# Splitting layer 0's first modulation shift between the Vector engine and the Tensor engine

A Trainium2 kernel in raw Bass, reviewed for correctness before it was run.

## The reference

~~~python
import math
import jax, jax.numpy as jnp
from jax import lax
import numpy as np
D_MODEL = 1024
BATCH = 1
SEQ = 512
DEPTH = 2
N_HEADS = D_MODEL // 128
HEAD_DIM = 64
ATTN_W = N_HEADS * 2 * HEAD_DIM
CONV_CH = D_MODEL
CONV_K = 31
D_FF = ((8 * D_MODEL // 3 + 255) // 256) * 256
NUM_BUCKETS = 32
MAX_DISTANCE = 128
Q_BLOCK = 128
N_BRANCH = 2
MIX_IN = 3 * ATTN_W + 2 * CONV_CH + N_BRANCH * D_MODEL
N_MOD = 9
EPS = 1e-6
kernel_name = "hybrid_diffattn_conformer_conv_macaron_adaln"
def rms_norm(x, g):
    xf = x.astype(jnp.float32)
    y = xf * lax.rsqrt(jnp.mean(xf * xf, axis=-1, keepdims=True) + EPS)
    return (y * g.astype(jnp.float32)).astype(x.dtype)
def layer_norm(x, g, b):
    xf = x.astype(jnp.float32)
    mu = jnp.mean(xf, axis=-1, keepdims=True)
    xc = xf - mu
    y = xc * lax.rsqrt(jnp.mean(xc * xc, axis=-1, keepdims=True) + EPS)
    return (y * g.astype(jnp.float32) + b.astype(jnp.float32)).astype(x.dtype)
def modulate(h, shift, scale):
    return h * (1 + scale[:, None, :]) + shift[:, None, :]
def swiglu(h, w_in, w_out):
    g, u = jnp.split(h @ w_in, 2, axis=-1)
    return (jax.nn.silu(g) * u) @ w_out
def t5_bucket(dist):
    n = jnp.maximum(dist, 0)
    max_exact = NUM_BUCKETS // 2
    nf = jnp.maximum(n, 1).astype(jnp.float32)
    large = max_exact + (jnp.log(nf / max_exact) / math.log(MAX_DISTANCE / max_exact)
                         * (NUM_BUCKETS - max_exact)).astype(jnp.int32)
    large = jnp.minimum(large, NUM_BUCKETS - 1)
    return jnp.where(n < max_exact, n, large)
def diff_attention(q, k, v, lam, rel_bias):
    B, S = q.shape[0], q.shape[1]
    nb = S // Q_BLOCK
    qb = q.reshape(B, nb, Q_BLOCK, N_HEADS, 2, HEAD_DIM).swapaxes(0, 1)
    kpos = jnp.arange(S)
    scale = HEAD_DIM ** -0.5
    table = rel_bias.astype(jnp.float32)
    neg = jnp.finfo(jnp.float32).min
    def block(args):
        qblk, i = args
        qpos = i * Q_BLOCK + jnp.arange(Q_BLOCK)
        dist = qpos[:, None] - kpos[None, :]
        bias = jnp.take(table, t5_bucket(dist), axis=1)
        s = jnp.einsum('bqhmd,bkhmd->bhmqk', qblk, k).astype(jnp.float32) * scale
        s = s + bias[None, :, None]
        s = jnp.where(dist >= 0, s, neg)
        p = jax.nn.softmax(s, axis=-1)
        w = p[:, :, 0] - lam * p[:, :, 1]
        return jnp.einsum('bhqk,bkhe->bqhe', w.astype(v.dtype), v)
    o = lax.map(block, (qb, jnp.arange(nb)))
    return o.swapaxes(0, 1).reshape(B, S, N_HEADS, 2 * HEAD_DIM)
def conformer_conv(u, w_dw, b_dw, ln_g, ln_b, w_out):
    a, g = jnp.split(u, 2, axis=-1)
    z = a * jax.nn.sigmoid(g)
    z = lax.conv_general_dilated(z, w_dw[:, None, :], window_strides=(1,),
                                 padding=[(CONV_K - 1, 0)],
                                 dimension_numbers=('NWC', 'WIO', 'NWC'),
                                 feature_group_count=CONV_CH) + b_dw
    z = jax.nn.silu(layer_norm(z, ln_g, ln_b))
    return z @ w_out
def setup_inputs(seed: int = 0) -> dict:
    key = jax.random.key(seed)
    ks = jax.random.split(key, 32)
    def nrm(k, shape, scale):
        return jax.random.normal(k, shape, jnp.float32) * scale
    def gain(k, shape):
        return 1.0 + 0.05 * jax.random.normal(k, shape, jnp.float32)
    L, D = DEPTH, D_MODEL
    return {
        "x": nrm(ks[0], (BATCH, SEQ, D), 1.0),
        "c": nrm(ks[1], (BATCH, D), 1.0),
        "ffn1_norm": gain(ks[2], (L, D)),
        "ffn1_w_in": nrm(ks[3], (L, D, 2 * D_FF), D ** -0.5),
        "ffn1_w_out": nrm(ks[4], (L, D_FF, D), D_FF ** -0.5),
        "mix_norm": gain(ks[5], (L, D)),
        "w_mix_in": nrm(ks[6], (L, D, MIX_IN), D ** -0.5),
        "lambda_q1": nrm(ks[7], (L, HEAD_DIM), 0.1),
        "lambda_k1": nrm(ks[8], (L, HEAD_DIM), 0.1),
        "lambda_q2": nrm(ks[9], (L, HEAD_DIM), 0.1),
        "lambda_k2": nrm(ks[10], (L, HEAD_DIM), 0.1),
        "subln_gain": gain(ks[11], (L, 2 * HEAD_DIM)),
        "w_attn_branch": nrm(ks[12], (L, ATTN_W, D), ATTN_W ** -0.5),
        "conv_dw": nrm(ks[13], (L, CONV_K, CONV_CH), CONV_K ** -0.5),
        "conv_dw_bias": nrm(ks[14], (L, CONV_CH), 0.02),
        "conv_ln_gain": gain(ks[15], (L, CONV_CH)),
        "conv_ln_bias": nrm(ks[16], (L, CONV_CH), 0.02),
        "w_conv_branch": nrm(ks[17], (L, CONV_CH, D), CONV_CH ** -0.5),
        "w_mix_out": nrm(ks[18], (L, D, D), D ** -0.5),
        "ffn2_norm": gain(ks[19], (L, D)),
        "ffn2_w_in": nrm(ks[20], (L, D, 2 * D_FF), D ** -0.5),
        "ffn2_w_out": nrm(ks[21], (L, D_FF, D), D_FF ** -0.5),
        "ada_w": nrm(ks[22], (L, D, N_MOD * D), 0.5 * D ** -0.5),
        "ada_b": nrm(ks[23], (L, N_MOD * D), 0.02),
        "rel_bias": nrm(ks[24], (N_HEADS, NUM_BUCKETS), 0.5),
        "final_norm": gain(ks[25], (D,)),
    }
def reference(x, c, ffn1_norm, ffn1_w_in, ffn1_w_out, mix_norm, w_mix_in,
              lambda_q1, lambda_k1, lambda_q2, lambda_k2, subln_gain,
              w_attn_branch, conv_dw, conv_dw_bias, conv_ln_gain, conv_ln_bias,
              w_conv_branch, w_mix_out, ffn2_norm, ffn2_w_in, ffn2_w_out,
              ada_w, ada_b, rel_bias, final_norm):
    B, S, _ = x.shape
    c_act = jax.nn.silu(c)
    for l in range(DEPTH):
        lam_init = 0.8 - 0.6 * math.exp(-0.3 * l)
        mod = c_act @ ada_w[l] + ada_b[l]
        sh1, sc1, g1, sh2, sc2, g2, sh3, sc3, g3 = jnp.split(mod, N_MOD, axis=-1)
        h = modulate(rms_norm(x, ffn1_norm[l]), sh1, sc1)
        x = x + 0.5 * g1[:, None, :] * swiglu(h, ffn1_w_in[l], ffn1_w_out[l])
        h = modulate(rms_norm(x, mix_norm[l]), sh2, sc2)
        proj = h @ w_mix_in[l]
        q, k, v, u, gates = jnp.split(
            proj, [ATTN_W, 2 * ATTN_W, 3 * ATTN_W, 3 * ATTN_W + 2 * CONV_CH], axis=-1)
        q = q.reshape(B, S, N_HEADS, 2, HEAD_DIM)
        k = k.reshape(B, S, N_HEADS, 2, HEAD_DIM)
        v = v.reshape(B, S, N_HEADS, 2 * HEAD_DIM)
        lam = (jnp.exp(jnp.sum(lambda_q1[l].astype(jnp.float32) * lambda_k1[l].astype(jnp.float32)))
               - jnp.exp(jnp.sum(lambda_q2[l].astype(jnp.float32) * lambda_k2[l].astype(jnp.float32)))
               + lam_init)
        o = diff_attention(q, k, v, lam, rel_bias)
        o = rms_norm(o, subln_gain[l]) * (1 - lam_init)
        y_attn = o.reshape(B, S, ATTN_W) @ w_attn_branch[l]
        y_conv = conformer_conv(u, conv_dw[l], conv_dw_bias[l], conv_ln_gain[l],
                                conv_ln_bias[l], w_conv_branch[l])
        ga, gb = jnp.split(gates, N_BRANCH, axis=-1)
        merged = jax.nn.sigmoid(ga) * y_attn + jax.nn.sigmoid(gb) * y_conv
        x = x + g2[:, None, :] * (merged @ w_mix_out[l])
        h = modulate(rms_norm(x, ffn2_norm[l]), sh3, sc3)
        x = x + 0.5 * g3[:, None, :] * swiglu(h, ffn2_w_in[l], ffn2_w_out[l])
    return rms_norm(x, final_norm)
_drawn_inputs = setup_inputs
def setup_inputs(seed=0):
    import zlib
    import numpy as np
    out = dict(_drawn_inputs(seed))
    spreads = {}
    factors = {'ffn1_norm': 5.051,
     'mix_norm': 4.316,
     'lambda_q1': 5.259,
     'lambda_k1': 59.56,
     'lambda_q2': 8.0,
     'lambda_k2': 8.0,
     'subln_gain': 6.356,
     'conv_dw_bias': 8.0,
     'conv_ln_gain': 6.245,
     'conv_ln_bias': 28.801,
     'ffn2_norm': 5.474}
    for name, (base, spread) in spreads.items():
        noise = np.random.default_rng([zlib.crc32(name.encode()), seed]).standard_normal(out[name].shape)
        drawn = base * np.exp(spread * noise) if base else spread * noise
        out[name] = __import__('jax').numpy.asarray(drawn.astype(out[name].dtype))
    for name, factor in factors.items():
        out[name] = (out[name] * factor).astype(out[name].dtype)
    return out
~~~

## The kernel before

This version passed the check below.

Parts that the change does not touch are left out, as marked.

~~~python
import math
from contextlib import ExitStack
import numpy as np
import concourse.bass as bass
from concourse import mybir
from concourse.bass import ds
F32 = mybir.dt.float32
F32R = mybir.dt.float32r
ACT = mybir.ActivationFunctionType
AX = mybir.AxisListType
ALU = mybir.AluOpType
P = 128
D = 1024
TOK = 512
DEPTH = 2
HEADS = D // 128
HD = 64
CK = 31
PADL = CK - 1
FF = ((8 * D // 3 + 255) // 256) * 256
BUCKETS = 32
MAXDIST = 128
EPS = 1e-6
FAR = 3.0e38
KT = D // P
FT = FF // P
QB = TOK // P
NMOD = 9
CHUNKS_IN = (3, 2)
CHUNKS_OUT = 4
CHUNK_SEQ = dict(ffn1_in=0, ffn1_out=3, ffn2_in=7)
GROUP = 6
GROUP_STEPS = ((0, 1), (2, 3), (4, 5), (6, 7), (), ())
PEELED = 3
OUT_STEPS = ((0, 1), (2, 3), (4, 5), (6, 7), (), ())
OUTG = (8, 8, 6)
assert sum(OUTG) == FT and DEPTH == 2 and PEELED + CHUNKS_IN[0] * GROUP <= FT
PH_PAIRS = dict(ffn1_in=FT, ffn1_out=12, mix=3 * HEADS, gb=KT // 2, ab=KT // 2, brb=KT // 2, mo=KT // 2, ffn2_in=FT, ffn2_out=12)
PH_USES = dict(ffn1_in=FT, ffn1_out=KT // 2, mix=3 * HEADS, gb=KT // 2, ab=KT // 2, brb=KT // 2, mo=KT // 2, ffn2_in=FT, ffn2_out=KT // 2)
def starts(sizes):
    out, at = {}, 0
    for name, n in sizes.items():
        out[name] = at
        at += n
    return out, at
PAIR0, PAIRS = starts(PH_PAIRS)
USE0, USES = starts(PH_USES)
AUXN = 3 + 2
AUX_NORM = (0, 1, AUXN - 1)
AUX_MEAN, AUX_VAR = 2, 3
RSN = 3 + 1
RS_NORM = (0, 1, RSN - 1)
RS_VAR = 2
UNITS = 3 * KT + KT
UNIT_NORM = (0, KT, UNITS - KT)
UNIT_LN = 2 * KT
ZERO_FFN1, ZERO_CONV, ZERO_LN, ZERO_MO, ZERO_FFN2, ZEROS = 1, 2, 3, 4, 5, 5
LN_MEAN, LN_VAR = 2, 4
ENTRY_SPLITS = {2: 0, 3: 1}
LN_SQUARES = {(3, 0): (0, 1, 2, 3), (3, 1): (4, 5), (4, 0): (6, 7)}
LN_UNITS = {(4, 1): (0,), (5, 0): (1, 2), (5, 1): (3,), (6, 0): (4, 5), (6, 1): (6,), (7, 0): (7,)}
LAST_TAPS = {(0, 0): (0, 6), (0, 1): (6, 12), (1, 0): (12, 18), (1, 1): (18, 23), (2, 0): (23, 29), (2, 1): (29, CK)}
PC_NORM = (0, 8, 16)
PC_DWB, PC_LNG, PC_LNB, PC_SUB, PC_ADA = 24, 32, 40, 48, 49
PC = PC_ADA + NMOD * KT
DVE_TAPS = CK
# ... lines 67 to 81 left out
def build(nc, a, onehot, out):
    ctx = ExitStack()
    names = {}
    def sem(name):
        if name not in names:
            names[name] = ctx.enter_context(nc.semaphore(name))
# ... lines 88 to 96 left out
    KB = 1024
    X = at("x_res", [P, KT, TOK], F32)
    h0 = place[0]
    HHI = at("h_hi", [P, KT, TOK], F32R)
    HLO = at("h_lo", [P, KT, TOK], F32R)
# ... lines 102 to 106 left out
    SQ = at("squares", [P, TOK], F32)
    SSUM = at("running_sum", [P, TOK], F32)
    RSTD = at("rstd", [P, TOK], F32)
    t0 = place[0]
    T = [at(f"scaled{i}", [P, TOK], F32) for i in range(2)]
    JUNK = [at(f"row_junk{i}", [P, D], F32, t0 + i * 4 * KB) for i in range(2)]
    F = [at(f"full{i}", [P, TOK], F32) for i in range(2)]
# ... lines 114 to 117 left out
    ACC = at("ada_acc", [P, D], F32)
    OT = at("o_t", [P, TOK], F32)
    ACCT = at("ada_acc_turned", [P, D], F32, raw_at)
    RED = at("ada_group_sums", [P, D // 32], F32)
    SELG = at("group_select", [P, P], F32)
    BT = at("bias_tile", [P, TOK], F32)
    ident = at("ident", [P, P], F32)
    invd = at("inv_d", [P, P], F32)
    PT = at("params", [P, DEPTH * PC], F32)
    PT2 = at("params2", [P, 2 * KT], F32)
    CA = at("c_act", [P, KT], F32)
    MODC = at("modulation", [P, DEPTH * NMOD * KT], F32)
    AC = at("norm_scale", [P, 3, KT], F32)
    GC = at("gates", [P, 3, KT], F32)
# ... lines 132 to 134 left out
    SHP = at("shift_parts", [P, 3, KT, 2], F32R)
    wshift = at("w_shift", [P, 2], F32)
    CW = at("conv_taps", [P, DEPTH * HEADS, CK], F32)
# ... lines 138 to 152 left out
    SHI = at("s_hi", [P, FT, TOK], F32R, r0)
    SLO = at("s_lo", [P, FT, TOK], F32R, r0 + FT * TOK * 4)
    AOHI = at("ao_hi", [P, KT, TOK], F32R, r0)
    AOLO = at("ao_lo", [P, KT, TOK], F32R, r0 + 16 * KB)
    C = at("conv", [P, KT, TOK], F32, r0 + 32 * KB)
    CHI = at("conv_hi", [P, KT, TOK], F32R, r0 + 32 * KB)
    GA = at("gate_a", [P, KT, TOK], F32, r0 + 48 * KB)
    MHI = at("merged_hi", [P, KT, TOK], F32R, r0 + 48 * KB)
    MLO = at("merged_lo", [P, KT, TOK], F32R, r0)
    ph = r0 + 64 * KB
    QHI = at("q_hi", [P, TOK], F32R, ph)
    KHI = at("k_hi", [P, TOK], F32R, ph + 2 * KB)
    QLO = at("q_lo", [P, TOK], F32R, raw_at)
    KLO = at("k_lo", [P, TOK], F32R, raw_at + 2 * KB)
    VT = at("v_t", [P, TOK], F32, ph + 4 * KB)
    V = at("v", [P, QB, P], F32, ph + 6 * KB)
    WT = at("weights_t", [P, QB, TOK], F32, ph + 8 * KB)
    GB = at("gate_b", [P, KT, TOK], F32, ph)
    CLO = at("conv_lo", [P, KT, TOK], F32R, ph + 16 * KB)
    PR = [[at(f"probs{par}_{m}", [P, (3 + par) * P], F32, ph + 16 * KB + par * 3 * KB + m * (3 + par) * 512)
           for m in range(2)] for par in range(2)]
    z0 = ph + 23 * KB
    Z = at("glu", [P, TOK + 32], F32, z0)
    CAB = [at(f"conv_part{i}", [P, TOK], F32, z0 + 2176 + 2 * KB * i) for i in range(2)]
    whi_next = [at(f"w_hi_next{s}", [P, 8, P], F32R, r0 + 64 * KB + s * 4 * KB) for s in range(2)]
    wlo_next = [at(f"w_lo_next{s}", [P, 8, P], F32R, r0 + 72 * KB + s * 4 * KB) for s in range(2)]
    ADA0 = at("ada_first", [P, KT, 2 * D], F32, r0)
    XS = at("x_rows", [P, QB, D], F32, r0 + 64 * KB)
    s0 = r0 + 80 * KB
    PV = [at(f"param_rows{l}", [P, P], F32, s0 + 512 * l) for l in range(DEPTH)]
    PV2 = at("param_rows2", [P, P], F32, s0 + 1024)
    OH = at("onehot_sb", [P, TOK + P], F32, s0 + 1536)
    TBR = at("table_rows", [P, BUCKETS], F32, s0 + 4096)
    TB = at("table_t", [P, HEADS], F32, s0 + 4224)
    TBX = at("table_wide", [P, HEADS, P // HEADS], F32, s0 + 4256)
    LV = at("lambda_rows", [P, DEPTH, 4, HD], F32, s0 + 8352)
    ACC0 = at("ada_acc_first", [P, 2 * D], F32, raw_at)
    BR = at("bias_row", [P, TOK + P], F32, s0 + 12448)
    CWR = at("tap_rows", [P, DEPTH, D], F32, h0)
    YO = at("y_rows", [P, QB, D], F32, h0)
    yroot = at("y_root", [P, QB], F32)
    yrstd = at("y_rstd", [P, QB], F32)
    bank = [ctx.enter_context(nc.psum_tensor(f"bank{i}", [P, TOK], F32)) for i in range(8)]
    G = bank[0:2]
    S = bank[2:4]
    TP = bank[4:6]
    O = bank[6]
    AUX = bank[7]
    def flat(t):
        return t[:, :, :].rearrange("p k t -> p (k t)")
    def tile(view, j, width=TOK):
        return view[:, ds(j * width, width)]
    X2, C2, GA2, GB2 = flat(X), flat(C), flat(GA), flat(GB)
    SHI2, SLO2, MHI2, MLO2 = flat(SHI), flat(SLO), flat(MHI), flat(MLO)
    AOHI2, AOLO2, CW2 = flat(AOHI), flat(AOLO), flat(CW)
    HHI2, HLO2 = flat(HHI), flat(HLO)
    BD = nc.dram_tensor("bias_rows", [HEADS + 1, P * (TOK + P)], F32, kind="Internal")
    w_in = [a["ffn1_w_in"].rearrange("l (k p) f -> p (l k) f", p=P), a["ffn2_w_in"].rearrange("l (k p) f -> p (l k) f", p=P)]
    w_out = [a["ffn1_w_out"].rearrange("l (k p) f -> p (l k) f", p=P), a["ffn2_w_out"].rearrange("l (k p) f -> p (l k) f", p=P)]
    w_mix = a["w_mix_in"].rearrange("l (k p) f -> p (l k) f", p=P)
    w_ab = a["w_attn_branch"].rearrange("l (k p) f -> p (l k) f", p=P)
    w_cb = a["w_conv_branch"].rearrange("l (k p) f -> p (l k) f", p=P)
    w_mo = a["w_mix_out"].rearrange("l (k p) f -> p (l k) f", p=P)
    w_ada = a["ada_w"].rearrange("l (k p) f -> p (l k) f", p=P)
# ... lines 217 to 230 left out
    def _(sp):
# ... lines 232 to 236 left out
        for k in range(KT):
            sp.dma_start(ADA0[:, k, D:2 * D], w_ada[:, k, D:2 * D]).then_inc(sem(f"ada0_scale{k}"), 16)
        for t in range(QB):
            sp.dma_start(XS[:, t, :], a["x"][0, t * P:(t + 1) * P, :]).then_inc(sem(f"x_in{t}"), 16)
        for s in range(2):
            sp.dma_start(raw[s][:, :, :], cols(w_in[0], 0, KT, s * FF)).then_inc(w_raw[s], 16)
        for k in range(KT):
            sp.dma_start(ADA0[:, k, 0:D], w_ada[:, k, 0:D]).then_inc(sem(f"ada0_shift{k}"), 16)
        for l in range(DEPTH):
            pair = l * PAIRS
# ... lines 247 to 270 left out
    def _(pool):
        pool.memset(ident[:, :], 0.0).then_inc(sem("ident0"), 1)
        pool.memset(invd[:, :], 1.0 / D).then_inc(sem("consts"), 1)
        pool.memset(eps[:, :], EPS).then_inc(sem("consts"), 1)
        pool.memset(minus_half[:, :], -0.5).then_inc(sem("minus_half"), 1)
        pool.wait_ge(sem("ident0"), 1)
        pool.affine_select(out=ident[:, :], in_=ident[:, :], compare_op=ALU.not_equal, fill=1.0, base=0,
                           pattern=[[-1, P]], channel_multiplier=1).then_inc(sem("consts"), 1)
        pool.wait_ge(w_raw[1], 16)
        for l in range(DEPTH):
            for n, name in enumerate(("lambda_q1", "lambda_k1", "lambda_q2", "lambda_k2")):
                pool.dma_start(LV[:, l, n, :], bass.AP(a[name].tensor, l * HD, [[0, P], [1, HD]]))\
                    .then_inc(sem("lambda_in"), 16)
        pool.wait_ge(sem("minus_half"), 1)
        pool.wait_ge(sem("row_var"), 1)
        pool.tensor_tensor(row_rstd[:, :], row_var[:, :], minus_half[:, :].to_broadcast([P, QB]), ALU.pow)\
            .then_inc(sem("row_rstd"), 1)
        def ada_chunk(layer, m, seq):
            for k in range(KT):
                if k < 4:
                    pool.wait_ge(sem("acc_parts"), seq)
                else:
                    pool.wait_ge(sem("ada_step"), seq * KT + (k - 3))
                pool.dma_start(ada_raw[k % 4][:, :], w_ada[:, ds(layer * KT + k, 1), ds(m * D, D)].rearrange("p o f -> p (o f)"))\
                    .then_inc(sem(f"ada_in{k % 4}"), 16)
        pool.wait_ge(sem("ada0_step"), 2 * KT)
        pool.wait_ge(sem("br_copied"), 2)
        for c in range(HEADS):
            src = BD[0, :]
            pool.dma_start(bass.AP(src.tensor, src.offset + c * (P // HEADS) * (TOK + P),
                                   [[P * (TOK + P), HEADS], [TOK + P, P // HEADS], [1, TOK + P]]), BR[:, :]).then_inc(sem("br_out"), 16)
        pool.wait_ge(sem("lam_dots"), 2 * DEPTH)
        pool.wait_ge(sem("br_out"), 16 * HEADS)
        pool.wait_ge(sem("mod_summed"), 1)
        for l in range(DEPTH):
            with pool.Fori(0, CHUNKS_IN[0]) as g:
                ada_chunk(l, g + 2, l * NMOD + g)
            with pool.Fori(0, CHUNKS_OUT) as g:
                ada_chunk(l, g + (2 + CHUNKS_IN[0]), l * NMOD + CHUNK_SEQ["ffn1_out"] + g)
            with pool.Fori(0, HEADS) as h:
                pool.wait_ge(sem("o_var"), l * HEADS + 1 + h)
                pool.tensor_tensor(orstd[:, :], ovar[:, :], minus_half[:, :].to_broadcast([P, QB]), ALU.pow)\
                    .then_inc(sem("o_rstd"), 1)
            if l + 1 < DEPTH:
                with pool.Fori(0, CHUNKS_IN[1]) as g:
                    pool.wait_ge(acc_read[1], l * USES + USE0["mo"])
                    ada_chunk(l + 1, g, l * NMOD + CHUNK_SEQ["ffn2_in"] + g)
        for i in range(4):
            pool.wait_ge(sem(f"ada_in{i}"), (DEPTH * NMOD - CHUNKS_IN[1]) * (KT // 4) * 16)
    @block.scalar
    def _(act):
# ... lines 322 to 341 left out
        def norm_units(l, k, pair):
            first = l == 0 and k == 0
            if first:
                act.wait_ge(sem("modc_ready"), 1)
            else:
                root(l * AUXN + AUX_NORM[k], l * UNITS + UNIT_NORM[k])
# ... lines 348 to 376 left out
        act.wait_ge(sem("pt_ready"), 1)
        act.activation(CA[:, :], PT2[:, KT:2 * KT], ACT.Silu).then_inc(sem("ca_ready"), 1)
        for l in range(DEPTH):
            for r, n, src in param_rows(l):
# ... lines 381 to 601 left out
    def _(dve):
# ... lines 603 to 625 left out
        def unit_lo(u, b, lo, hi, shift=None):
# ... lines 627 to 629 left out
            else:
                ins = dve.scalar_tensor_tensor(out=lo, in0=T[b][:, :], scalar=shift, in1=hi.bitcast(F32),
                                               op0=ALU.add, op1=ALU.subtract)
            ins.then_inc(sem("unit_lo"), 1)
        def unit_rest(u, b, lo, hi):
            dve.wait_ge(sem("unit_hi"), u + 1)
# ... lines 636 to 697 left out
        def update_x(pair, slot, bank_use, t, k, j):
            dve.wait_ge(w_used[slot], pair + 1)
            dve.scalar_tensor_tensor(out=tile(X2, j), in0=G[t][:, :], scalar=GC[:, k, ds(j, 1)], in1=tile(X2, j),
                                     op0=ALU.mult, op1=ALU.add).then_inc(acc_read[t], 1)
        def add_square(n8, j):
            dve.wait_ge(sem("sq_ready"), n8 + j + 1)
            dve.wait_ge(sem("ssum_add"), n8 + j)
            dve.tensor_tensor(SSUM[:, :], SSUM[:, :], SQ[:, :], ALU.add).then_inc(sem("ssum_add"), 1)
        def ada_step(seq, k):
            n = seq * KT + k
            dve.wait_ge(sem(f"ada_in{k % 4}"), (seq * (KT // 4) + (k // 4 + 1)) * 16)
            if k == 0:
                dve.wait_ge(sem("acc_parts"), seq)
                ins = dve.tensor_scalar(ACC[:, :], ada_raw[0][:, :], CA[:, 0:1], None, ALU.mult)
            else:
                dve.wait_ge(sem("ada_step"), n)
                ins = dve.scalar_tensor_tensor(out=ACC[:, :], in0=ada_raw[k % 4][:, :], scalar=CA[:, k:k + 1],
                                               in1=ACC[:, :], op0=ALU.mult, op1=ALU.add)
            ins.then_inc(sem("ada_step"), 1)
        def chunk_parts(seq):
            dve.wait_ge(sem("ada_step"), (seq + 1) * KT)
            dve.transpose(ACCT[:, :], ACC[:, :]).then_inc(sem("acc_turned"), 1)
            dve.wait_ge(sem("acc_turned"), seq + 1)
            dve.wait_ge(sem("mod_summed"), seq + 1)
            dve.tensor_reduce(RED[:, :], ACCT[:, :].rearrange("p (b r) -> p b r", r=32), AX.X, ALU.add)\
                .then_inc(sem("acc_parts"), 1)
        def first_parts(part, n):
            dve.wait_ge(sem("ada0_step"), (n + 1) * KT)
            dve.transpose(ACC[:, :], ACC0[:, part * D:(part + 1) * D]).then_inc(sem("first_turned"), 1)
            dve.wait_ge(sem("first_turned"), n + 1)
            dve.wait_ge(sem("scale0_summed"), n)
            dve.tensor_reduce(RED[:, :], ACC[:, :].rearrange("p (b r) -> p b r", r=32), AX.X, ALU.add)\
                .then_inc(sem("first_parts"), 1)
        def quarter_columns(c0):
            for q in range(4):
                quarter = slice(q * 32, (q + 1) * 32)
                ins = dve.tensor_tensor(MODC[quarter, c0:c0 + KT], O[quarter, q:D // 32:4],
                                        PT[quarter, PC_ADA + c0:PC_ADA + c0 + KT], ALU.add)
            return ins
        def chunk_columns(layer, hc, turn):
            dve.wait_ge(sem("mod_summed"), turn + 1)
            for q in range(4):
                quarter = slice(q * 32, (q + 1) * 32)
                ins = dve.tensor_tensor(MODC[quarter, ds(layer * (NMOD * KT) + hc * 4, KT)], O[quarter, q:D // 32:4],
                                        PT[quarter, ds(layer * PC + PC_ADA + hc * 4, KT)], ALU.add)
            ins.then_inc(sem("modc_ready"), 1)
        def scale_columns(l, k):
            return dve.scalar_tensor_tensor(out=AC[:, k, :], in0=MODC[:, ds(l * (NMOD * KT) + (3 * k + 1) * KT, KT)],
                                            scalar=1.0, in1=PT[:, ds(l * PC + PC_NORM[k], KT)], op0=ALU.add, op1=ALU.mult)
# ... lines 747 to 755 left out
        for q in range(4):
            quarter = slice(q * 32, (q + 1) * 32)
            ins = dve.tensor_copy(SELG[quarter, :].rearrange("r (q c) -> r q c", c=32),
                                  ident[quarter, q * 32:(q + 1) * 32].unsqueeze(1).to_broadcast([32, 4, 32]))
        ins.then_inc(sem("selg"), 1)
        def bias_table():
            dve.wait_ge(sem("tbp_ready"), 1)
# ... lines 763 to 767 left out
        def first_step(part, name, k):
            acc, cut = ACC0[:, part * D:(part + 1) * D], slice(part * D, (part + 1) * D)
            dve.wait_ge(sem(f"ada0_{name}{k}"), 16)
            if k == 0:
                dve.tensor_scalar(acc, ADA0[:, 0, cut], CA[:, 0:1], None, ALU.mult).then_inc(sem("ada0_step"), 1)
                return
            dve.wait_ge(sem("ada0_step"), (1 - part) * KT + k)
            dve.scalar_tensor_tensor(out=acc, in0=ADA0[:, k, cut], scalar=CA[:, k:k + 1], in1=acc,
                                     op0=ALU.mult, op1=ALU.add).then_inc(sem("ada0_step"), 1)
        dve.wait_ge(sem("ca_ready"), 1)
        for k in range(KT):
            first_step(1, "scale", k)
            if k == 1:
                bias_table()
        first_parts(1, 0)
        for l in range(DEPTH):
            dve.wait_ge(sem("ptp_ready"), l + 2)
            dve.tensor_copy(PT[:, l * PC:(l + 1) * PC], TP[l][:, 0:PC]).then_inc(sem("pt_ready"), 1)
        dve.wait_ge(sem("pt_ready"), 1 + DEPTH)
        dve.wait_ge(sem("scale0_summed"), 1)
        quarter_columns(KT).then_inc(sem("scale0_ready"), 1)
        dve.wait_ge(sem("scale0_ready"), 1)
        scale_columns(0, 0).then_inc(sem("ac_ready"), 1)
        dve.wait_ge(sem("ac_ready"), 1)
        w_lo_part(0, 0)
        plain_lo(0, 0)
        plain_lo(0, 1)
        w_lo_part(0, 1)
        for j in range(2, KT):
            plain_lo(0, j)
        for k in range(KT):
            first_step(0, "shift", k)
        first_parts(0, 1)
        norm_begin(0, 0)
        dve.wait_ge(sem("mod_summed"), 1)
        quarter_columns(0).then_inc(sem("modc_ready"), 1)
        dve.wait_ge(sem("modc_ready"), 1)
        shift_columns(0, 0)
        for l in range(DEPTH):
            for w in range(2):
                n_in, n_out = f"ffn{w + 1}_in", f"ffn{w + 1}_out"
                norm_units(l, 2 * w, l * PAIRS + PAIR0[n_in], (1.0, 1.0))
                if l == 0 and w == 0:
                    dve.wait_ge(sem("lambda_in"), 16 * 4 * DEPTH)
                    for m in range(DEPTH):
                        for n in range(2):
                            dve.tensor_tensor_reduce(LV[:, m, 2 * n, :], LV[:, m, 2 * n, :], LV[:, m, 2 * n + 1, :], 1.0, 0.0,
                                                     ALU.mult, ALU.add, lam_dot[:, 2 * m + n:2 * m + n + 1]).then_inc(sem("lam_dots"), 1)
                f = l * 2 + w
                dve.wait_ge(sem("shift_read"), 2 * (l * 3 + 2 * w + 1))
                dve.tensor_scalar(F[1][:, :], F[1][:, :], wshift[:, 0:1], None, ALU.add).then_inc(sem("first_gate"), 1)
                dve.wait_ge(sem("first_gate"), f + 1)
                dve.wait_ge(sem("g_tanh"), f * FT + 1)
                dve.scalar_tensor_tensor(out=T[1][:, :], in0=T[0][:, :], scalar=1.0, in1=F[1][:, :],
                                         op0=ALU.add, op1=ALU.mult).then_inc(sem("first_t"), 1)
                w_lo_part(l * PAIRS + PAIR0[n_in] + 2, 0)
                dve.wait_ge(sem("first_t"), f + 1)
                dve.scalar_tensor_tensor(out=F[0][:, :], in0=SQ[:, :], scalar=wshift[:, 1:2], in1=T[1][:, :],
                                         op0=ALU.add, op1=ALU.mult).then_inc(sem("first_s"), 1)
                dve.wait_ge(sem("s_hi"), f * FT + 1)
                dve.tensor_tensor(SLO[:, 0, :], F[0][:, :], SHI[:, 0, :].bitcast(F32), ALU.subtract).then_inc(sem("s_lo"), 1)
                def ffn_tile(i, seq=0, steps=(), split=True, banks=G):
# ... lines 830 to 835 left out
                    dve.scalar_tensor_tensor(out=T[1][:, :], in0=T[0][:, :], scalar=1.0, in1=banks[0][:, :],
                                             op0=ALU.add, op1=ALU.mult).then_inc(acc_read[0], 1)
                    for k in steps[:1]:
                        ada_step(seq, k)
# ... lines 840 to 874 left out
                if w and chunks:
                    dve.wait_ge(sem("modc_ready"), (l + 1) * NMOD + 1)
                    scale_columns(l + 1, 0).then_inc(sem("ac_ready"), 1)
                    shift_columns(l + 1, 0)
                    dve.wait_ge(sem("ac_ready"), l * 3 + 4)
                if w == 0:
                    dve.wait_ge(sem("modc_ready"), l * NMOD + CHUNKS_IN[0] + 1)
                    scale_columns(l, 1)
                    gate_columns(l, 0).then_inc(sem("ac_ready"), 1)
# ... lines 884 to 919 left out
                norm_units(l, 1, l * PAIRS + PAIR0["mix"], (-HD ** -0.5, 1.0))
                dve.wait_ge(sem("modc_ready"), l * NMOD + CHUNKS_IN[0] + CHUNKS_OUT + 1)
                scale_columns(l, 2)
                for k in (1, 2):
# ... lines 924 to 929 left out
                def taps(h, lo, hi):
                    q = l * HEADS + h
                    for t in range(lo, hi):
# ... lines 933 to 941 left out
                        else:
                            dve.wait_ge(sem("tap_done"), q * DVE_TAPS + (t - 1))
                            ins = dve.scalar_tensor_tensor(out=CAB[t % 2][:, :], in0=Z[:, t:t + TOK], scalar=wt,
                                                           in1=CAB[t % 2][:, :], op0=ALU.mult, op1=ALU.add)
                        ins.then_inc(sem("tap_done"), 1)
                def chains(h):
                    q = l * HEADS + h
                    dve.wait_ge(sem("tap_done"), (q + 1) * DVE_TAPS)
                    dve.tensor_tensor(tile(C2, h), CAB[0][:, :], CAB[1][:, :], ALU.add).then_inc(sem("c_ready"), 1)
                    dve.wait_ge(sem("csum"), q)
                    dve.wait_ge(sem("ssum_clear"), l * ZEROS + 1 + ZERO_CONV)
                    dve.wait_ge(sem("c_ready"), q + 1)
                    dve.tensor_tensor(SSUM[:, :], SSUM[:, :], tile(C2, h), ALU.add).then_inc(sem("csum"), 1)
                def head_lo(hh, lo, hi):
                    dve.wait_ge(sem("ao_hi"), hh + 1)
                    dve.scalar_tensor_tensor(out=lo, in0=AUX[:, :], scalar=subg[:, ds(l, 1)], in1=hi.bitcast(F32),
                                             op0=ALU.mult, op1=ALU.subtract).then_inc(sem("ao_lo"), 1)
                def mix(h, first):
# ... lines 960 to 965 left out
                    def scores(i):
# ... lines 967 to 971 left out
                        for m in range(2):
                            dve.tensor_tensor_reduce(PR[par][m][:, 0:n], S[m][:, 0:n], BT[:, TOK - n:TOK], 1.0, FAR,
                                                     ALU.add, ALU.min, nmx[:, par, m:m + 1]).then_inc(sem("max_done"), 1)
                    def row_scales(i):
                        par, si = i % 2, hh * 4 + (QB - 1 - i)
# ... lines 977 to 981 left out
                    def combine(i):
# ... lines 983 to 987 left out
                        dve.scalar_tensor_tensor(out=p0, in0=p1, scalar=rlam[:, par:par + 1], in1=p0,
                                                 op0=ALU.mult, op1=ALU.add).then_inc(sem("w_ready"), 1)
                    def query_lo():
                        dve.wait_ge(sem("qk_hi"), 2 * hh + 1)
# ... lines 992 to 996 left out
                    if first:
                        n = l * 3 + 1
                        dve.wait_ge(sem("shift_read"), 2 * n + 2)
                        dve.tensor_scalar(F[1][:, :], F[1][:, :], -HD ** -0.5, wshift[:, 0:1], ALU.mult, ALU.add).then_inc(sem("first_qk"), 1)
                        dve.tensor_scalar(SQ[:, :], SQ[:, :], wshift[:, 1:2], None, ALU.add).then_inc(sem("first_qk"), 1)
                        for m, (lo, full, hi) in enumerate(((QLO, F[1], QHI), (KLO, SQ, KHI))):
                            dve.wait_ge(sem("first_qk"), 2 * l + m + 1)
# ... lines 1004 to 1044 left out
                    dve.scalar_tensor_tensor(out=Z[:, PADL:PADL + TOK], in0=F[1][:, :], scalar=1.0, in1=T[1][:, :],
                                             op0=ALU.add, op1=ALU.mult).then_inc(sem("z_ready"), 1)
                mix(0, True)
                with dve.Fori(1, HEADS) as h:
# ... lines 1049 to 1053 left out
                def add_ln(n):
                    dve.wait_ge(sem("lnsq"), l * KT + n + 1)
                    dve.wait_ge(sem("lnadd"), l * KT + n)
                    dve.tensor_tensor(SSUM[:, :], SSUM[:, :], (SQ, F[0])[n % 2][:, :], ALU.add).then_inc(sem("lnadd"), 1)
                for j in range(KT):
                    p = l * PAIRS + PAIR0["gb"] + j
                    for t in range(2):
                        if j >= KT // 2:
                            n = 2 * (j - KT // 2) + t
                            dve.wait_ge(w_used[t], p + 1)
                            dve.scalar_tensor_tensor(out=GA[:, n, :], in0=GA[:, n, :], scalar=1.0, in1=G[t][:, :],
                                                     op0=ALU.add, op1=ALU.mult).then_inc(acc_read[t], 1)
                        w_lo_part(p + 1, t)
                        if (j, t) == (1, 1):
# ... lines 1068 to 1102 left out
                with dve.Fori(0, KT // 2) as i:
                    for t in range(2):
# ... lines 1105 to 1108 left out
                        dve.scalar_tensor_tensor(out=T[t][:, :], in0=tile(GB2, j), scalar=1.0, in1=G[t][:, :],
                                                 op0=ALU.add, op1=ALU.mult).then_inc(acc_read[t], 1)
                        dve.wait_ge(acc_read[t], l * USES + USE0["brb"] + i + 1)
                        dve.wait_ge(sem("m_lo"), l * KT + j)
                        dve.tensor_tensor(F[t][:, :], tile(GA2, j), T[t][:, :], ALU.add).then_inc(sem("merged"), 1)
                        w_lo_part(l * PAIRS + PAIR0["brb"] + i + 1, t)
                        dve.wait_ge(sem("m_hi"), l * KT + j + 1)
# ... lines 1116 to 1139 left out
    def _(pe):
        def slab(pair, slot, acc, hi, lo, k0=0, n=8, first=True, last=True, ready=None, at=()):
            pe.wait_ge(w_hi[slot], pair + 1)
            pe.wait_ge(w_lo[slot], pair + 1)
            for k in range(n):
# ... lines 1145 to 1151 left out
                mm = pe.matmul(acc, wl, hi[:, k0 + k, :], start=False, stop=last and k == n - 1)
            mm.then_inc(w_used[slot], 1)
        def two_slabs(pair, use, ready, shift=None, at={}, banks=G, late=False, weights=(whi, wlo)):
            lag = 4
            for k in range(KT + lag):
                if k in at:
                    at[k]()
                for slot, n in ((1, k - lag), (0, k)):
# ... lines 1160 to 1162 left out
                        pe.wait_ge(w_hi[slot], pair + 1)
                        pe.wait_ge(w_lo[slot], pair + 1)
                        if banks is G:
                            pe.wait_ge(acc_read[slot], use)
                    if slot == 0:
                        ready(n)
                    wh, wl, acc = weights[0][slot][:, n, :], weights[1][slot][:, n, :], banks[slot][:, :]
                    pe.matmul(acc, wh, HHI[:, n, :], start=n == 0, stop=False)
                    pe.matmul(acc, wh, HLO[:, n, :], start=False, stop=False)
                    if shift is not None and not late:
                        pe.matmul(S[slot][:, 0:2], wh, SHP[:, shift, n, :], start=n == 0, stop=False)
                        pe.matmul(S[slot][:, 0:2], wl, SHP[:, shift, n, :], start=False, stop=n == KT - 1)
                    mm = pe.matmul(acc, wl, HHI[:, n, :], start=False, stop=n == KT - 1)
                    if n == KT - 1:
                        if not late:
                            mm.then_inc(w_used[slot], 1)
                    elif shift is not None and slot == 1:
                        mm.then_inc(sem("plain_read"), 1)
            if late:
                norm_mean(0, 0)
                pe.wait_ge(sem("scale0_ready"), 1)
                first_sum(1).then_inc(sem("mod_summed"), 1)
                pe.wait_ge(sem("shift_parts"), 2)
                for slot in range(2):
                    for n in range(KT):
                        wh, wl = whi[slot][:, n, :], wlo[slot][:, n, :]
                        pe.matmul(S[slot][:, 0:2], wh, SHP[:, shift, n, :], start=n == 0, stop=False)
                        mm = pe.matmul(S[slot][:, 0:2], wl, SHP[:, shift, n, :], start=False, stop=n == KT - 1)
                    mm.then_inc(w_used[slot], 1)
        def entry(l, k, name):
            n = l * 3 + k
            pair, use = l * PAIRS + PAIR0[name], l * USES + USE0[name]
            if n:
                pe.wait_ge(sem("shift_parts"), 2 * (n + 1))
            two_slabs(pair, use, lambda j: pe.wait_ge(sem("plain_lo"), n * KT + j + 1), k,
                      {3: lambda: norm_mean(l * AUXN + AUX_NORM[k], n * KT)} if n else {}, late=n == 0)
            two_slabs(pair + 1, use + 1, lambda j: pe.wait_ge(sem("unit_lo"), l * UNITS + UNIT_NORM[k] + j + 1),
                      banks=G if name == "mix" else TP, weights=(whi, wlo) if n else (whi_next, wlo_next))
        def turn_rows(j):
            pe.wait_ge(sem("y_gained"), j + 1)
            if j >= 2:
                pe.wait_ge(sem("y_copied"), j - 1)
            for t in range(QB):
                mm = pe.transpose(TP[j % 2][:, t * P:(t + 1) * P], T[j % 2][:, t * P:(t + 1) * P], ident[:, :])
            mm.then_inc(sem("yt_ready"), 1)
        def token_sums():
            pe.wait_ge(sem("ssum_add"), DEPTH * 3 * KT - 1)
# ... lines 1210 to 1222 left out
        def mod_sum_parts(turn):
            pe.wait_ge(sem("acc_parts"), turn)
            pe.wait_ge(sem("modc_ready"), turn)
            pe.matmul(O[:, 0:D // 32], SELG[:, :], RED[:, :], start=True, stop=True).then_inc(sem("mod_summed"), 1)
        pe.wait_ge(sem("consts"), 3)
# ... lines 1228 to 1240 left out
        for l in range(DEPTH):
            for h in range(HEADS):
                mm = pe.transpose(G[l][:, h * CK:(h + 1) * CK], CWR[0:CK, l, h * P:(h + 1) * P], ident[0:CK, 0:CK])
            mm.then_inc(sem("tapsp_ready"), 1)
        for n in range(2 * QB):
            t, half = n // 2, n % 2
# ... lines 1247 to 1253 left out
            for j in range(4):
                mm = pe.transpose(bank[2 + half][:, j * P:(j + 1) * P], XS[:, t, (half * 4 + j) * P:(half * 4 + j + 1) * P],
                                  ident[:, :])
            mm.then_inc(sem("xp_ready"), 1)
        pe.wait_ge(sem("pt_ready"), 1 + DEPTH)
        pe.wait_ge(sem("cw_ready"), DEPTH)
        for l in range(DEPTH):
            pe.wait_ge(sem("o_scaled"), l * HEADS * QB)
            for w in range(2):
# ... lines 1263 to 1311 left out
                def turn_weights(i, hh):
# ... lines 1313 to 1318 left out
                    for j in range(i + 1):
                        mm = pe.transpose(TP[i % 2][:, j * P:(j + 1) * P], PR[i % 2][0][:, j * P:(j + 1) * P], ident[:, :])
                    mm.then_inc(sem("t_ready"), 1)
                def values(hh):
                    pe.wait_ge(sem("wt_ready"), hh * 4 + 4)
                    pe.wait_ge(sem("o_scaled"), hh * QB)
                    for t in range(QB):
                        for j in range(t + 1):
                            mm = pe.matmul(O[:, t * P:(t + 1) * P], WT[:, j, t * P:(t + 1) * P], V[:, j, :],
                                           start=(j == 0), stop=(j == t))
                    mm.then_inc(sem("o_ready"), 1)
                def turn_output(hh):
                    pe.wait_ge(sem("o_scaled"), (hh + 1) * QB)
                    pe.wait_ge(sem("ao_lo"), hh)
                    for t in range(QB):
                        mm = pe.transpose(AUX[:, t * P:(t + 1) * P], OT[:, t * P:(t + 1) * P], ident[:, :])
                    mm.then_inc(sem("o_turned"), 1)
                def mix(h, first):
                    hh = l * HEADS + h
                    p = l * PAIRS + PAIR0["mix"] + h * 3
                    b = l * USES + USE0["mix"] + h * 3
                    def scores(i):
                        si, n = hh * 4 + (QB - 1 - i), (i + 1) * P
                        pe.wait_ge(sem("max_done"), si * 2)
                        for term, (q, k) in enumerate(((QHI, KHI), (QHI, KLO), (QLO, KHI))):
                            for m in range(2):
                                mm = pe.matmul(S[m][:, 0:n], q[m * HD:(m + 1) * HD, i * P:(i + 1) * P],
                                               k[m * HD:(m + 1) * HD, 0:n], start=term == 0, stop=term == 2)
                        mm.then_inc(sem("s_ready"), 1)
                    def turn_v():
                        pe.wait_ge(acc_read[0], b + 2)
                        pe.wait_ge(sem("wt_ready"), hh * 4)
                        for j in range(QB):
                            mm = pe.transpose(TP[0][:, j * P:(j + 1) * P], VT[:, j * P:(j + 1) * P], ident[:, :])
                        mm.then_inc(sem("vtp_ready"), 1)
                    if first:
                        entry(l, 1, "mix")
# ... lines 1356 to 1416 left out
        for t in range(QB):
            mm = pe.matmul(AUX[:, t:t + 1], SQ[:, t * P:(t + 1) * P], invd[:, 0:1], start=False, stop=t == QB - 1)
        mm.then_inc(sem("y_means"), 1)
        turn_rows(KT - 1)
    ctx.close()
NAMES = ["x", "c", "ffn1_norm", "ffn1_w_in", "ffn1_w_out", "mix_norm", "w_mix_in", "lambda_q1", "lambda_k1",
# ... lines 1423 to 1425 left out
def kernel(**inputs):
# ... lines 1427 to 1430 left out
    for name in NAMES:
        arr = np.ascontiguousarray(inputs[name])
        arrays[f"in_{name}"] = arr
        aps[name] = nc.dram_tensor(f"in_{name}", arr.shape, F32, kind="ExternalInput").ap()
    sel = bias_selection()
    arrays["in_bias_selection"] = sel
    onehot = nc.dram_tensor("in_bias_selection", sel.shape, F32, kind="ExternalInput").ap()
    out = nc.dram_tensor("out_0", (1, TOK, D), F32, kind="ExternalOutput").ap()
# ... lines 1439 to 1442 left out
~~~

## The change

The first shift vector of layer 0 was built from eight multiply-accumulate steps on the Vector engine, which sit on the start-up path. This version keeps five steps there (`DVE_SHIFT = 5`). The Tensor engine forms the other three row tiles as fp32 matrix-vector products in spare columns 64 to 71 of bank `O`. The Vector engine adds those columns to the bias in a new `shift_base` tile, and the group sums are then added to that to give the modulation columns.

~~~diff
--- before.py
+++ after.py
@@ -22,8 +22,9 @@
 MAXDIST = 128
 EPS = 1e-6
 FAR = 3.0e38
 KT = D // P
+DVE_SHIFT = 5
 FT = FF // P
 QB = TOK // P
 NMOD = 9
 CHUNKS_IN = (3, 2)
@@ -191,8 +192,9 @@
     CWR = at("tap_rows", [P, DEPTH, D], F32, h0)
     YO = at("y_rows", [P, QB, D], F32, h0)
     yroot = at("y_root", [P, QB], F32)
     yrstd = at("y_rstd", [P, QB], F32)
+    shift_base = at("shift_base", [P, KT], F32)
     bank = [ctx.enter_context(nc.psum_tensor(f"bank{i}", [P, TOK], F32)) for i in range(8)]
     G = bank[0:2]
     S = bank[2:4]
     TP = bank[4:6]
@@ -292,9 +294,10 @@
                 else:
                     pool.wait_ge(sem("ada_step"), seq * KT + (k - 3))
                 pool.dma_start(ada_raw[k % 4][:, :], w_ada[:, ds(layer * KT + k, 1), ds(m * D, D)].rearrange("p o f -> p (o f)"))\
                     .then_inc(sem(f"ada_in{k % 4}"), 16)
-        pool.wait_ge(sem("ada0_step"), 2 * KT)
+        pool.wait_ge(sem("ada0_step"), KT + DVE_SHIFT)
+        pool.wait_ge(sem("shift_products"), 1)
         pool.wait_ge(sem("br_copied"), 2)
         for c in range(HEADS):
             src = BD[0, :]
             pool.dma_start(bass.AP(src.tensor, src.offset + c * (P // HEADS) * (TOK + P),
@@ -721,9 +724,9 @@
             dve.wait_ge(sem("mod_summed"), seq + 1)
             dve.tensor_reduce(RED[:, :], ACCT[:, :].rearrange("p (b r) -> p b r", r=32), AX.X, ALU.add)\
                 .then_inc(sem("acc_parts"), 1)
         def first_parts(part, n):
-            dve.wait_ge(sem("ada0_step"), (n + 1) * KT)
+            dve.wait_ge(sem("ada0_step"), KT + n * DVE_SHIFT)
             dve.transpose(ACC[:, :], ACC0[:, part * D:(part + 1) * D]).then_inc(sem("first_turned"), 1)
             dve.wait_ge(sem("first_turned"), n + 1)
             dve.wait_ge(sem("scale0_summed"), n)
             dve.tensor_reduce(RED[:, :], ACC[:, :].rearrange("p (b r) -> p b r", r=32), AX.X, ALU.add)\
@@ -794,14 +797,20 @@
         plain_lo(0, 1)
         w_lo_part(0, 1)
         for j in range(2, KT):
             plain_lo(0, j)
-        for k in range(KT):
+        for k in range(DVE_SHIFT):
             first_step(0, "shift", k)
         first_parts(0, 1)
+        dve.wait_ge(sem("shift_products"), 1)
+        dve.tensor_tensor(shift_base[:, :], O[:, 64:64 + KT], PT[:, PC_ADA:PC_ADA + KT], ALU.add).then_inc(sem("shift_base"), 1)
         norm_begin(0, 0)
         dve.wait_ge(sem("mod_summed"), 1)
-        quarter_columns(0).then_inc(sem("modc_ready"), 1)
+        dve.wait_ge(sem("shift_base"), 1)
+        for q in range(4):
+            quarter = slice(q * 32, (q + 1) * 32)
+            ins = dve.tensor_tensor(MODC[quarter, 0:KT], O[quarter, q:D // 32:4], shift_base[quarter, :], ALU.add)
+        ins.then_inc(sem("modc_ready"), 1)
         dve.wait_ge(sem("modc_ready"), 1)
         shift_columns(0, 0)
         for l in range(DEPTH):
             for w in range(2):
@@ -1180,8 +1189,15 @@
                         mm.then_inc(sem("plain_read"), 1)
             if late:
                 norm_mean(0, 0)
                 pe.wait_ge(sem("scale0_ready"), 1)
+                for k in range(DVE_SHIFT, KT):
+                    pe.wait_ge(sem(f"ada0_shift{k}"), 16)
+                for j in range(KT):
+                    for k in range(DVE_SHIFT, KT):
+                        mm = pe.matmul(O[:, 64 + j:64 + j + 1], ADA0[:, k, j * P:(j + 1) * P], CA[:, k:k + 1],
+                                       start=k == DVE_SHIFT, stop=k == KT - 1)
+                mm.then_inc(sem("shift_products"), 1)
                 first_sum(1).then_inc(sem("mod_summed"), 1)
                 pe.wait_ge(sem("shift_parts"), 2)
                 for slot in range(2):
                     for n in range(KT):
~~~

## The check

The check is the build for the chip, then a run in the instruction-level simulator with its race detector on. The run must end, and the outputs must be finite and agree with the reference within bounds. The ways it can end:

A. it passes
B. a data race: two accesses to the same memory (SBUF, PSUM or DRAM) that nothing orders, a PSUM bank conflict among them
C. a semaphore race: a wait that different increments can meet, or an increment or clear that is not ordered with a wait and can change what the wait sees
D. deadlock or hang: instructions wait on each other for ever, whether the build finds the cycle, the simulator stops, or the run times out
E. NaN or inf turns up in an output or on the way
F. wrong values: finite, but they differ from the reference by more than the check allows
G. a read of memory that was never written or still holds another tile's data, or an access out of bounds
H. the build refuses the kernel: no space, an operand or instruction that the hardware rules do not allow, or a check of the builder such as low-precision accumulation
I. the chip stops the program with an error

## The review, before the run

**Bank `O`, the new sharing (least trusted).** Bank `O` now carries two things at start-up. Columns 64 to 71 hold the products, and columns 0 to 31 hold the group sums of `first_sum(1)`.

- The Tensor engine's order is: products, `mm.then_inc(sem("shift_products"), 1)`, then `first_sum(1).then_inc(sem("mod_summed"), 1)`.
- The Vector engine's order is: `first_parts(0, 1)`, whose reduce raises `first_parts`; then `dve.wait_ge(sem("shift_products"), 1)`; then the `tensor_tensor` that reads `O[:, 64:64 + KT]`.

`first_sum` is not shown and not changed. It must wait for the second `first_parts`, because it reads `RED`. That increment comes before the Vector read of `O` in program order, so it does not cover the read. The new semaphore `shift_base`, raised when the read completes, is waited on only by the Vector engine. No visible Tensor wait holds `first_sum(1)` until the read has finished.

Both possible timings overlap:
- If the products finish first, the reduce's increment releases the Tensor matmul while the Vector engine goes straight on to the read.
- If the reduce finishes first, `shift_products` releases the read, and `first_sum(1)` is the next Tensor instruction.

The columns are disjoint, but both accesses cover all 128 partitions of one bank. The Trainium skill's PSUM page says a Tensor write and a Vector read in the same bank and quadrant collide even at different columns, and must be ordered by semaphore. The older code keeps this rule on `O`: `mod_sum_parts` waits `modc_ready`, and `values` waits `o_scaled`. A Tensor wait on `shift_base` before `first_sum(1)` is missing.

**Other accesses to `O`.** The products wait `scale0_ready`, raised after `quarter_columns(KT)` has read the scale sums, so that earlier read is ordered. The final quarter adds wait `mod_summed`. Later group sums wait `modc_ready`. These are safe.

**Written bits.** Each column group runs k = 5, 6, 7 with start on 5 and is finished before the next column starts. A later start clears bits but not data. `values` already relies on this in the same bank, and `first_sum(1)` leaves columns 64 to 71 intact.

**Counts.** `ada0_step` reaches 8 + 5 = 13. `first_parts` waits 8, then 8 + 5 = 13. Pool waits 13. `first_step(0, ...)` waits 9 to 12. All visible waits can be met.

**Deadlock.** The products need `scale0_ready`, the shift loads 5 to 7 and the earlier plain slabs, all issued before the Vector engine blocks on `shift_products`. `norm_mean(0, 0)` comes before the products, and `norm_begin(0, 0)` now comes after that wait. This is safe if `norm_begin` only consumes the Tensor result. The Pool path through `row_var` and `row_rstd` suggests so, but both bodies are hidden.

**Layout.** Product column j, partition p, is feature 128j + p. The quarter form places feature 128j + 32q + r at partition 32q + r, column j. They agree, and the bias is added once.

**`ADA0` and `ACC0` reuse.** The Tensor engine waits all three loads. `SHI` and `SLO` overwrite that region only after shift matmuls that follow the products, and the Vector engine has waited `shift_products`. Pool waits `mod_summed` before refilling `raw_at`.

**Operands.** `CA` is ready through `scale0_ready`. The products are fp32 with a moving width of 1, a form already used with `invd[:, 0:1]`. `shift_base` takes 32 bytes per partition, and its read-back waits on its own semaphore. Splitting the fp32 sum changes only rounding.

The main way this passes is a detector that compares bytes rather than banks.

A 0.13, B 0.75, C 0.01, D 0.05, E 0.01, F 0.02, G 0.01, H 0.01, I 0.01.

Forecast: B

## The result

The version failed with a data race.

~~~text
PsumBankConflict: PSUM bank conflict (core 0): DVE READ(bank6) and the earlier PE WRITE(bank6) both use PSUM bank 6, partitions 0-31, and nothing orders them: the earlier instruction is PE instruction #129 and engine DVE is only synchronized with PE instructions through #128. Two engines may not access one 2048-byte PSUM bank within the same 32-partition quadrant at the same time, reads included and whether or not their bytes overlap (here partitions 0-127 on PE and 0-127 on DVE): the bank is one single-ported RAM per partition and the hardware does not arbitrate. On trn2 the NEFF runs to completion and NRT reports TRAINIUM_NC_ERROR_TYPE_PSUM_COLLISION (NRT_EXEC_COMPLETED_WITH_ERR, code 1004), a colliding read can return corrupted data and a colliding Activation or DVE write is mostly dropped; measured for every pairing of a PE write, an Activation read or write and a DVE read or write in one block, clean across quadrants and across banks. Order the two with a semaphore wait, or put them on different banks. (neuron-cc's scheduler fences such pairs, in a pass concourse does not run; Tile serializes the accesses to each PSUM bank.)
Prior Instruction I-6939 :  PE Matmult wait:S[first_parts]>=2 out=[dt.float32@bank6_set:[[512, 128], [1, 32]]] in=[dt.float32@ada_group_sums_74_set:[[32, 128], [1, 32]], dt.float32@group_select_75_set:[[128, 128], [1, 128]]] start_tensor_calc=True stop_tensor_calc=True tile_size=(128, 128) tile_position=(0, 0)  update:S[mod_summed]++1
Current Instruction I-3054 : DVE TensorTensor wait:S[shift_products]>=1 out=[dt.float32@shift_base_151_set:[[8, 128], [1, 8]]] in=[dt.float32@bank6_set+64:[[512, 128], [1, 8]], dt.float32@params_79_set+49:[[242, 128], [1, 8]]] op=AluOpType.add  update:S[shift_base]++1
~~~

## The repair

A later version passed the same check. Against the failing version:

~~~diff
--- before.py
+++ after.py
@@ -796,19 +796,19 @@
         plain_lo(0, 0)
         plain_lo(0, 1)
         w_lo_part(0, 1)
         for j in range(2, KT):
             plain_lo(0, j)
         for k in range(DVE_SHIFT):
             first_step(0, "shift", k)
         first_parts(0, 1)
         dve.wait_ge(sem("shift_products"), 1)
-        dve.tensor_tensor(shift_base[:, :], O[:, 64:64 + KT], PT[:, PC_ADA:PC_ADA + KT], ALU.add).then_inc(sem("shift_base"), 1)
+        dve.tensor_tensor(shift_base[:, :], S[0][:, 0:KT], PT[:, PC_ADA:PC_ADA + KT], ALU.add).then_inc(sem("shift_base"), 1)
         norm_begin(0, 0)
         dve.wait_ge(sem("mod_summed"), 1)
         dve.wait_ge(sem("shift_base"), 1)
         for q in range(4):
             quarter = slice(q * 32, (q + 1) * 32)
             ins = dve.tensor_tensor(MODC[quarter, 0:KT], O[quarter, q:D // 32:4], shift_base[quarter, :], ALU.add)
         ins.then_inc(sem("modc_ready"), 1)
         dve.wait_ge(sem("modc_ready"), 1)
         shift_columns(0, 0)
@@ -1188,19 +1188,19 @@
                     elif shift is not None and slot == 1:
                         mm.then_inc(sem("plain_read"), 1)
             if late:
                 norm_mean(0, 0)
                 pe.wait_ge(sem("scale0_ready"), 1)
                 for k in range(DVE_SHIFT, KT):
                     pe.wait_ge(sem(f"ada0_shift{k}"), 16)
                 for j in range(KT):
                     for k in range(DVE_SHIFT, KT):
-                        mm = pe.matmul(O[:, 64 + j:64 + j + 1], ADA0[:, k, j * P:(j + 1) * P], CA[:, k:k + 1],
+                        mm = pe.matmul(S[0][:, j:j + 1], ADA0[:, k, j * P:(j + 1) * P], CA[:, k:k + 1],
                                        start=k == DVE_SHIFT, stop=k == KT - 1)
                 mm.then_inc(sem("shift_products"), 1)
                 first_sum(1).then_inc(sem("mod_summed"), 1)
                 pe.wait_ge(sem("shift_parts"), 2)
                 for slot in range(2):
                     for n in range(KT):
                         wh, wl = whi[slot][:, n, :], wlo[slot][:, n, :]
                         pe.matmul(S[slot][:, 0:2], wh, SHP[:, shift, n, :], start=n == 0, stop=False)
                         mm = pe.matmul(S[slot][:, 0:2], wl, SHP[:, shift, n, :], start=False, stop=n == KT - 1)
~~~

## Which parts matter

Each of these was run through the same check:

- only the part of the repair at lines 805 to 805 (from `dve.tensor_tensor(shift_base[:, :], O[:, 64:64 + KT], PT[:, PC_ADA:PC_`) of the failing version: gave wrong values ("output 0 (1, 512, 1024): relative error 5.763e-01 (under 2e-2 is asked for); farthest at (0, 184, 983): 4.6581807136535645 for -0.6845489740371704")
- only the part of the repair at lines 1197 to 1197 (from `mm = pe.matmul(O[:, 64 + j:64 + j + 1], ADA0[:, k, j * P:(j + 1) * P],`) of the failing version: read memory that it had not written, or went out of bounds ("RuntimeError: Attempt to read data for psum tensor bank6 (id: 7) accessed memory that's uninitialized")

## Why

The change gives bank `O` (bank 6) a second tenant during start-up, and one pair of accesses to that bank is left unordered.

The Tensor engine writes the products to `O[:, 64 + j:64 + j + 1]`, and the last one raises `shift_products`. The next statement is `first_sum(1).then_inc(sem("mod_summed"), 1)`. The body of `first_sum` is left out, but the tool prints its matmul: output 32 columns at the start of bank 6, inputs `ada_group_sums` and `group_select`, wait `S[first_parts]>=2`, update `S[mod_summed]++1`.

The Vector engine runs `first_parts(0, 1)`, whose reduce brings `first_parts` to 2. It then waits `shift_products` and reads `O[:, 64:64 + KT]` into `shift_base`.

None of the four semaphores in view orders this pair:

- `first_parts` is raised before the Vector read in program order. It releases the matmul without saying that the read is done.
- `shift_products` is raised before `first_sum(1)` in Tensor order. It tells the Vector engine about the products and nothing about the later matmul.
- `mod_summed`, which would order the read after the matmul, is waited on only after the read.
- `shift_base`, which would order the matmul after the read, is waited on only by the Vector engine in the code shown.

The message matches. The earlier instruction is PE #129, and DVE is synchronized only through #128, which fits the last product matmul. The columns are disjoint (0 to 31 against 64 to 71), but the checker's rule covers the whole 2048-byte bank per 32-partition quadrant. Both accesses span partitions 0 to 127. The reported quadrant is 0-31.

The repair changes two lines. The products go to `S[0][:, j:j + 1]`, and the Vector engine reads `S[0][:, 0:KT]`. `S[0]` is bank 2, so `first_sum(1)` and the read no longer share a bank, and neither has to wait for the other. This removes the conflict itself and does not merely quiet the check.

Bank 2's next visible Tensor write is the `SHP` matmuls into `S[slot][:, 0:2]`. They follow `pe.wait_ge(sem("shift_parts"), 2)`. The Vector engine reaches `shift_columns(0, 0)` only after the read, so if `shift_parts` is raised there, that pair is ordered. That body is left out, but the repaired version passed the check.

The part runs show that both lines are needed:

- Moving only the read gave wrong values. The products stayed in `O` unread, and `shift_base` took whatever bank 2 already held. The start-up transposes of `XS` into `bank[2 + half]` had written there, which would explain finite data.
- Moving only the write left the Vector engine reading columns of `O` that nothing had written, and the simulator stopped on uninitialized bank 6.

The `DVE_SHIFT` counts, Pool's waits, the `shift_base` tile and the quarter adds are unchanged in the passing version and have nothing to do with the fault.

A smaller alternative is `pe.wait_ge(sem("shift_base"), 1)` before `first_sum(1)` (not run). It would keep the products in `O` but make the Tensor engine wait for the read.

The evidence does not settle whether the products or the reduce finished first. It also does not show what exactly bank 2 held in the read-only run.

## On a chip

It could do harm on a chip. The Trainium skill's PSUM page reports, as measured on trn2, that a TensorE write and a VectorE read in one bank and quadrant collide when they overlap in time, even at disjoint columns, with status 1004 and, for most colliding reads, some wrong data, less of it for smaller footprints; here that could put bad values into `shift_base` and the first shift. How often the two would overlap in this kernel is not run.

## The review in hindsight

The forecast was right, and so was the mechanism. The deciding step was asking what each semaphore certifies: "That increment comes before the Vector read of `O` in program order, so it does not cover the read." The review then noted that `shift_base` is waited on only by the Vector engine, and tried both timings.

It inferred that `first_sum` must wait for the second `first_parts`, because the matmul reads `RED`. The tool's line `wait:S[first_parts]>=2` confirms this.

The main way to pass that it named, a detector comparing bytes, is answered by the message: the rule holds "whether or not their bytes overlap". No real flaw shows in the steps the runs tested.

## What to carry to other kernels

When a change puts a second result into spare columns of a PSUM bank, check every pair of accesses by different engines to that bank and quadrant, since disjoint columns do not separate them. For each pair, find a semaphore raised by the first access itself, or by a later instruction that cannot complete before it (a trailing nop on the same engine does not count, since it can fire while the access is still in flight), and waited on before the second; one raised earlier does not show that the first access has finished. When moving such a result to another bank, move the writer and the reader together, and check the new bank's accesses by other engines both before and after.
